# A change to a kernel

A Trainium2 kernel in raw Bass. Each change is traced through the code before it is run; then its result is given, and at the end why.

## The inputs

From the reference program:

~~~python
D_MODEL = 2048
BATCH = 1
SEQ = 512
DEPTH = 1
N_META = 16
MIX_WIDTH = D_MODEL
RWKV_WIDTH = MIX_WIDTH // 2
RWKV_HEAD_DIM = 64
RWKV_HEADS = RWKV_WIDTH // RWKV_HEAD_DIM
RWKV_LORA_W = 64
RWKV_LORA_A = 64
RWKV_SHIFT_COLS = 3 * RWKV_WIDTH + RWKV_LORA_W + RWKV_LORA_A
RWKV_COLS = RWKV_SHIFT_COLS + RWKV_WIDTH
DIFF_WIDTH = MIX_WIDTH - RWKV_WIDTH
DIFF_HEAD_DIM = 64
DIFF_V_DIM = 2 * DIFF_HEAD_DIM
DIFF_HEADS = DIFF_WIDTH // DIFF_V_DIM
DIFF_COLS = 4 * DIFF_WIDTH
IN_COLS = RWKV_COLS + DIFF_COLS
ROPE_THETA = 10000.0
Q_BLOCK = 128
NORM_EPS = 1e-6
GN_EPS = 64e-5
SUBLN_EPS = 1e-5
kernel_name = "hymba_rwkv7_diffattn_hybrid"
_drawn_inputs = setup_inputs
def setup_inputs(seed: int = 0) -> dict:
    key = jax.random.key(seed)
    ks = jax.random.split(key, 24)
    f32 = jnp.float32
    nrm = lambda k, shape, s: jax.random.normal(k, shape, f32) * s
    H, Dh = RWKV_HEADS, RWKV_HEAD_DIM
    return {
        "x": nrm(ks[0], (BATCH, SEQ, D_MODEL), 1.0),
        "meta_tokens": nrm(ks[1], (N_META, D_MODEL), 1.0),
        "pre_norm_w": 1.0 + nrm(ks[2], (DEPTH, D_MODEL), 0.05),
        "w_in": nrm(ks[3], (DEPTH, D_MODEL, IN_COLS), D_MODEL ** -0.5),
        "rwkv_mu": jax.random.uniform(ks[4], (DEPTH, RWKV_SHIFT_COLS), f32, 0.0, 1.0),
        "rwkv_w0": jax.random.uniform(ks[5], (DEPTH, RWKV_WIDTH), f32, -3.0, 1.0),
        "rwkv_w_up": nrm(ks[6], (DEPTH, RWKV_LORA_W, RWKV_WIDTH), 0.1),
        "rwkv_a0": nrm(ks[7], (DEPTH, RWKV_WIDTH), 0.1),
        "rwkv_a_up": nrm(ks[8], (DEPTH, RWKV_LORA_A, RWKV_WIDTH), 0.1),
        "rwkv_k_k": 0.85 + nrm(ks[9], (DEPTH, RWKV_WIDTH), 0.05),
        "rwkv_k_a": 1.0 + nrm(ks[10], (DEPTH, RWKV_WIDTH), 0.05),
        "rwkv_r_k": nrm(ks[11], (DEPTH, H, Dh), 0.1),
        "rwkv_gn_w": 1.0 + nrm(ks[12], (DEPTH, RWKV_WIDTH), 0.05),
        "rwkv_gn_b": nrm(ks[13], (DEPTH, RWKV_WIDTH), 0.01),
        "diff_lam_q1": nrm(ks[14], (DEPTH, DIFF_HEAD_DIM), 0.1),
        "diff_lam_k1": nrm(ks[15], (DEPTH, DIFF_HEAD_DIM), 0.1),
        "diff_lam_q2": nrm(ks[16], (DEPTH, DIFF_HEAD_DIM), 0.1),
        "diff_lam_k2": nrm(ks[17], (DEPTH, DIFF_HEAD_DIM), 0.1),
        "diff_subln_w": 1.0 + nrm(ks[18], (DEPTH, DIFF_V_DIM), 0.05),
        "w_out": nrm(ks[19], (DEPTH, MIX_WIDTH, D_MODEL), MIX_WIDTH ** -0.5),
        "post_norm_w": 1.0 + nrm(ks[20], (DEPTH, D_MODEL), 0.05),
    }
def setup_inputs(seed=0):
    import zlib
    import numpy as np
    out = dict(_drawn_inputs(seed))
    spreads = {}
    factors = {'rwkv_k_k': 200.0,
     'rwkv_gn_b': 35.274,
     'diff_lam_q1': 200.0,
     'diff_subln_w': 9.322,
     'rwkv_a0': 4.271,
     'rwkv_k_a': 3.654,
     'rwkv_gn_w': 3.952,
     'diff_lam_q2': 3.097}
    for name, (base, spread) in spreads.items():
        noise = np.random.default_rng([zlib.crc32(name.encode()), seed]).standard_normal(out[name].shape)
        drawn = base * np.exp(spread * noise) if base else spread * noise
        out[name] = __import__('jax').numpy.asarray(drawn.astype(out[name].dtype))
    for name, factor in factors.items():
        out[name] = (out[name] * factor).astype(out[name].dtype)
    return out
~~~

## The kernel

This version passes the check below. Parts that the changes do not touch are left out, as marked.

~~~python
import math
import numpy as np
import concourse.bass as bass
from concourse import mybir
from contextlib import ExitStack
F32 = mybir.dt.float32
F32R = mybir.dt.float32r
F16 = mybir.dt.float16
ALU = mybir.AluOpType
ACT = mybir.ActivationFunctionType
AX = mybir.AxisListType.X
P = 128
# ... lines 13 to 15 left out
L = SEQ + META
KT = D // P
RW = 1024
NP_ = RW // P
HD = 64
# ... lines 21 to 23 left out
NC = TP // CH
TG = 5
TPX = TG * P
GC = 3
NG = NC // GC
UK = 4
UPT = KT // UK
RING = 4
# ... lines 32 to 37 left out
FULL = {"rwkv": (True, True, True, False), "attn": (False, True, True, False)}
# ... lines 39 to 52 left out
def constants():
# ... lines 54 to 56 left out
    ident = (s == t).astype(np.float32)
# ... lines 58 to 76 left out
    turned = np.where(i % HD < HD // 2, -1.0, 1.0)[:, None]
    rope = np.concatenate([np.cos(ang), turned * np.sin(ang)], 1).astype(np.float32)
    return f32, f16, rope
LEVELS = 6
# ... lines 81 to 87 left out
def hybrid_layer(nc, x, meta_tokens, pre_norm_w, w_in, rwkv_mu, rwkv_w0, rwkv_w_up, rwkv_a0, rwkv_a_up,
# ... lines 89 to 91 left out
    with ctx:
        def sb(name, shape, dt=F32):
            return ctx.enter_context(nc.sbuf_tensor(name, shape, dt))
        def sem(name):
            return ctx.enter_context(nc.semaphore(name))
        hn_hi = sb("hn_hi", [P, KT, L], F32R)
        hn_lo = sb("hn_lo", [P, KT, L], F32R)
        w_raw = sb("w_raw", [P, RING, UK * P])
        w_hi = sb("w_hi", [P, RING, UK * P], F32R)
        w_lo = sb("w_lo", [P, RING, UK * P], F32R)
# ... lines 102 to 122 left out
        arena = sb("arena", [P, ARENA])
# ... lines 124 to 146 left out
        bpad = carve("rwkv", "bpad", NC * P).rearrange("p (c t) -> p c t", c=NC)
        kpad = carve("rwkv", "kpad", NC * P).rearrange("p (c t) -> p c t", c=NC)
        vpad = carve("rwkv", "vpad", NC * P).rearrange("p (c t) -> p c t", c=NC)
        def two(name, n, dt=F32):
            return [carve("rwkv", f"{name}{b}", n, dt) for b in range(2)]
        bk_tok = two("bk_tok", 2 * GC * P)
        v_tok = two("v_tok", GC * P)
        t_t = two("t_t", GC * P)
# ... lines 155 to 168 left out
        ab_hi = carve("rwkv", "ab_hi", GC * P, F16)
        ab_lo = carve("rwkv", "ab_lo", GC * P, F16)
        lv = carve("rwkv", "lv", (LEVELS - 1) * GC * P, F16)
        x16 = carve("rwkv", "x16", GC * P, F16)
        xt16 = carve("rwkv", "xt16", GC * P, F16)
        z16 = carve("rwkv", "z16", GC * P, F16)
# ... lines 175 to 179 left out
        r16 = z16
# ... lines 181 to 222 left out
        ident, ident16 = c32v("ident"), c16v(0)
        inside = c16[:, (1 + LEVELS) * P:]
        level_masks = c16[:, P:(1 + LEVELS) * P].rearrange("p (l t) -> p l t", l=LEVELS)
        tiles = [ctx.enter_context(nc.psum_tensor(f"tile{b}", [P, 1024], F32)) for b in range(2)]
        ma = ctx.enter_context(nc.psum_tensor("ma", [P, 1024], F32))
        mb = ctx.enter_context(nc.psum_tensor("mb", [P, 1024], F32))
        S = {}
        def s(name):
            if name not in S:
                S[name] = sem(name)
# ... lines 233 to 239 stand in the diff
        BONUS_AT = 24
        STAGE_DVE = (4, 5.3, 6, 6.7, 7.6, 9)
        LORA_LAG = 4
        def inv_at(g, step):
            return INV_AT + INV_SPAN * g + INV_SPAN * step / INV_STEPS
        def chain_at(g, step, late):
            if late:
                return LATE_AT + LATE_SPAN * step / CHAIN_STEPS
            return INV_AT + INV_SPAN * (g + 1) + CHAIN_LAG + CHAIN_SPAN * step / CHAIN_STEPS
# ... lines 249 to 252 left out
        def rwkv_work(i, work, gn, stage, group_norm, inverse, chain):
            gens = []
            if gn:
                gens += [chain(i, NG - 1, 1, work, gn), group_norm(i, work)]
            if work == "rwkv":
                gens.append(stage(i, gn))
                for g in range(NG):
                    if g < NG - 1:
                        gens.append(chain(i, g, 0, work, gn))
# ... lines 262 to 270 stand in the diff
            return table[:, at + i:at + i + 1] if isinstance(i, int) else table[:, bass.ds(i + at, 1)]
        def out_banks(n):
            a, b = (tiles[0], tiles[1]) if n % 2 == 0 else (ma, mb)
# ... lines 274 to 281 left out
        def upto(gens, place):
            while True:
                due = [g for g in gens if g[1] is not None and g[1] <= place]
                if not due:
                    return
                g = min(due, key=lambda g: g[1])
                g[1] = next(g[0], None)
# ... lines 289 to 310 left out
        def iterations(eng, body):
            for part in ITER:
# ... lines 313 to 315 left out
                else:
                    lo, hi, proj, work, gn = part
# ... lines 318 to 320 left out
        def _(sp):
# ... lines 322 to 334 left out
            def load_unit(slot, col, rows0):
                src = w_in[0, rows0:rows0 + UK * P, col].rearrange("(k p) c -> p k c", p=P)
                sp.dma_start(w_raw[:, slot, :].rearrange("p (k c) -> p k c", k=UK),
                             src).then_inc(arrived[slot], 16)
# ... lines 339 to 392 left out
                        sp.wait_ge(s("out_made_pool"), h + 1)
                    sp.dma_start(outs[:, t, cols], proj_out[:, t, cols]).then_inc(s("out_stored"), 16)
            sp.wait_ge(s("out_stored"), 16 * 8)
# ... lines 396 to 406 stand in the diff
                                  stop=(kt == KT - 1 and w is w_lo))
                return last
            pe.wait_ge(s("const_in"), 16)
            pe.wait_ge(s("par_in"), 16 * 10)
            nc.tensor.transpose(ma[:, 0:N_PAR], par_rows[0:N_PAR, :], ident[0:N_PAR, 0:N_PAR]
# ... lines 412 to 414 left out
            for k in range(KT + LORA_LAG):
                if k < KT:
# ... lines 417 to 419 left out
                    mm(o[:, EDGE:EDGE + META], xm[0:META, k * P:(k + 1) * P], norm_d[0:META, 4 * P:4 * P + META],
# ... lines 421 to 439 left out
            def gn_pe(i, work):
# ... lines 441 to 446 left out
                mm(mb[:, 0:SEQ], c32v("centre"), ysum, start=True, stop=True).then_inc(s("centre_done"), 1)
# ... lines 448 to 459 left out
            def stage_pe(i, gn):
# ... lines 461 to 464 left out
                if gn:
                    pe.wait_ge(s("inv_taken"), n * NG - NG)
# ... lines 467 to 469 left out
                mm(ma[:, 512:TP], wu, lora[:, 512:TP], start=True, stop=True).then_inc(s("z_done"), 1)
# ... lines 471 to 476 left out
                mm(mb[:, 0:512], au, lora[:, 0:512], start=True, stop=True)
                mm(mb[:, 512:TP], au, lora[:, 512:TP], start=True, stop=True).then_inc(s("a_done"), 1)
# ... lines 479 to 481 left out
                for m in range(TG):
                    last = nc.tensor.transpose(mb[:, m * P:(m + 1) * P], emi[:, m * P:(m + 1) * P], ident)
# ... lines 484 to 487 left out
                if gn:
                    pe.wait_ge(s("y_made"), n - 1)
                mm(mb[:, 0:SEQ], c32v("block"), rkp[:, CH:TP], start=True, stop=True).then_inc(s("bonus_done"), 1)
# ... lines 491 to 536 stand in the diff
                    else:
# ... lines 538 to 573 stand in the diff
                n = groups_so_far(i, g, late)
                for c in range(GC):
                    ch = g * GC + c
                    m = chunks_so_far(i, ch, late)
                    yield chain_at(g, 0.5 + 3 * c, late)
                    if c == 0:
                        pe.wait_ge(s("inv_taken"), n)
                        if late and work == "rwkv":
# ... lines 582 to 593 left out
                    mm(o, ak_t[b][:, c, :], vb, start=(ch == 0), stop=True).then_inc(s("g_done"), 1)
# ... lines 595 to 600 left out
                    mm(o, t_t[b][:, c * P:(c + 1) * P], g_sb, start=True, stop=True).then_inc(s("u_done"), 1)
# ... lines 602 to 604 left out
                    mm(o, bk_tok[b][:, (GC + c) * P:(GC + c + 1) * P], vb, start=False,
                       stop=True).then_inc(s("s_done"), 1)
# ... lines 607 to 610 left out
            def attn_stage_pe(i, gn):
# ... lines 612 to 614 left out
                if gn:
                    pe.wait_ge(s("y_made"), NP_)
                    pe.wait_ge(s("inv_taken"), NP_ * NG)
# ... lines 618 to 622 left out
                nc.tensor.transpose(ma[0:META, 512:512 + P], xr[:, 512:L], ident).then_inc(s("vt_turned"), 1)
            def attn_pe(i, gn):
                n = i - NP_
                for qi in range(4):
# ... lines 627 to 650 left out
                    nc.tensor.transpose(ma[0:META, 512:512 + P], prob[0][:, m * P:m * P + META],
                                        ident).then_inc(s("at_turned"), 1)
# ... lines 653 to 655 left out
                    for m in range(qi + 1):
                        mm(o, vt[:, m * P:(m + 1) * P], attn_t[:, m * P:(m + 1) * P], start=(m == 0), stop=False)
                    m = qi + 1
                    mm(o, vt[0:META, m * P:(m + 1) * P], attn_t[0:META, 4 * P:5 * P], start=False,
                       stop=True).then_inc(s("pv_done"), 1)
                at = attn_at(gn, 3)
                yield at + 12
                pe.wait_ge(s("o_squared"), n * 4)
                pe.wait_ge(s("o_taken"), n * 4)
# ... lines 665 to 671 stand in the diff
                last.then_inc(s("o_turned"), 1)
            def out_feature(n, k, gens=()):
                banks = out_banks(n)
# ... lines 675 to 677 left out
                for t in range(4):
                    y = slice(t * P, (t + 1) * P)
                    mm(banks[t], hn_hi[:, k, y], w_hi[:, k % RING, :], start=(k == 0), stop=False)
                    mm(banks[t], hn_hi[:, k, y], w_lo[:, k % RING, :], start=False, stop=False)
                    last = mm(banks[t], hn_lo[:, k, y], w_hi[:, k % RING, :], start=False, stop=(k == KT - 1))
# ... lines 683 to 685 left out
            def body(i, proj, work, gn):
                gens = rwkv_work(i, work, gn, stage_pe, gn_pe, inv_pe, chain_pe)
                if work == "attn":
                    gens += [attn_stage_pe(i, gn), attn_pe(i, gn)]
                gens = begin(*gens)
                if proj is None:
                    upto(gens, -1)
                    pe.wait_ge(s("tile_freed"), N_TILES)
                    for k in range(KT - 1):
                        out_feature(0, k, gens)
                    upto(gens, 1000)
                    out_feature(0, KT - 1)
                    return
                for k in range(16):
                    q, h = divmod(k, UPT)
                    if proj is not None:
                        u = unit_of(i, k)
                        g = i * 4 + (q + 1)
                        if h == 0 and not (isinstance(i, int) and i == 0 and q == 0):
                            pe.wait_ge(s("tile_freed"), g - 1)
# ... lines 706 to 712 stand in the diff
                upto(gens, 1000)
            iterations(pe, body)
            pe.wait_ge(s("o_made"), NP_)
# ... lines 716 to 721 left out
        def _(act):
            A = nc.scalar.activation
            steps = Steps(act, "act_step")
            def split_hi(u, slot, turn):
                act.wait_ge(arrived[slot], turn * 16)
                if not (isinstance(u, int) and u < RING):
                    act.wait_ge(s("unit_used"), u - (RING - 1))
                nc.scalar.copy(w_hi[:, slot, :], w_raw[:, slot, :]).then_inc(s("hi_done"), 1)
            for n, t in enumerate((4, 0, 1, 2, 3)):
# ... lines 731 to 735 left out
                A(junk[0:rows, :], v, ACT.Square, accum_out=norm_s[0:rows, t:t + 1]).then_inc(s("norm_sq"), 1)
# ... lines 737 to 749 left out
            A(lam_s[:, 2:4], lam_s[:, 0:2], ACT.Exp).then_inc(s("lam_exp"), 1)
            act.wait_ge(s("unit_used"), UPT)
            act.wait_ge(s("zeroed"), 1)
            A(lora[:, PAD:TP], tiles[0][:, EDGE:EDGE + L], ACT.Copy, scale=om_mu[:, 24:25]).then_inc(s("lora_base"), 1)
            act.wait_ge(s("tile_freed"), 1)
            A(lora[0:HD, PAD:TP], lora[0:HD, PAD:TP], ACT.Tanh).then_inc(s("lora_made"), 1)
            def swap_halves(f):
                swap, src, w = ((q_swap, xk, SEQ), (k_swap, xv, L))[f]
                for rows in range(0, P, HD // 2):
                    other = rows ^ (HD // 2)
                    A(swap[rows:rows + HD // 2, 0:w], src[other:other + HD // 2, 0:w],
                      ACT.Copy).then_inc(s("swapped"), 1)
            def tile_act(i, proj, work, gn):
                if proj == "rwkv":
                    for q, (xt, mu) in enumerate(((xk, 8), (xv, 16), (xr, 0))):
                        yield 16 * q + 15.5
                        act.wait_ge(s("unit_used"), i * 16 + (8 + 4 * q))
                        if work == "rwkv":
                            act.wait_ge(s("bonus_taken" if q == 1 else "pads_made"), i)
# ... lines 769 to 778 left out
                A(tanh_g[:], tiles[0][:, 0:SEQ], ACT.Tanh, scale=0.5).then_inc(s("gate_tanh"), 1)
            def gn_act(i, work):
# ... lines 781 to 784 left out
                A(t512, mb[:, 0:SEQ], ACT.Copy).then_inc(s("centre_taken"), 1)
                A(t512b, mb[:, 0:SEQ], ACT.Square).then_inc(s("centre_taken"), 1)
                yield GN_AT + 6
                act.wait_ge(s("gn_powed"), n)
                A(t512b.rearrange("p (m d) -> p m d", d=HD), gn_pow.unsqueeze(2).broadcast_to([P, 8, HD]),
                  ACT.Copy).then_inc(s("gn_spread"), 1)
            def stage_act(i, gn):
# ... lines 792 to 796 left out
                A(rkp[:, 0:TP], xk[:], ACT.Square, scale=column(par, PC["k_k"], i - 1)).then_inc(s("sq_made"), 1)
# ... lines 798 to 800 left out
                A(tmp[:, PAD:TP], ma[:, PAD:TP], ACT.Tanh, scale=0.5,
# ... lines 802 to 805 left out
                A(tha, mb[:, 0:TP], ACT.Tanh, scale=0.5, bias=column(half_a0, 0, i - 1)).then_inc(s("a_made"), 1)
                yield 3
                act.wait_ge(s("kk_powed"), n)
                A(emi.rearrange("p (m d) -> p m d", d=HD), kk_pow.unsqueeze(2).broadcast_to([P, 2 * TG, HD]),
                  ACT.Copy).then_inc(s("kk_spread"), 1)
# ... lines 811 to 816 stand in the diff
                yield 5
                act.wait_ge(s("tile_freed"), i * 4 - 1)
                for h in range(2):
                    A(vpad[h * HD:(h + 1) * HD, :, h * CH:(h + 1) * CH],
                      xv[h * HD:(h + 1) * HD, :].rearrange("p (c t) -> p c t", c=NC),
                      ACT.Copy).then_inc(s("vpad_made"), 1)
                yield 14.5
# ... lines 824 to 829 stand in the diff
                    act.wait_ge(s("y_made"), n - 1)
                act.wait_ge(s("tile_freed"), i * 4 + 1)
                A(gate2[:], gate[:], ACT.Copy).then_inc(s("gate_moved"), 1)
            def inv_act(i, g):
# ... lines 834 to 855 stand in the diff
                    ch = g * GC + c
                    m = chunks_so_far(i, ch, late)
                    yield chain_at(g, 0.8 + 3 * c, late)
                    if ch == 0:
                        act.wait_ge(s("ends_made"), i)
# ... lines 861 to 863 left out
                    A(state0, state, ACT.Copy, scale=w_end[:, ch:ch + 1]).then_inc(s("s_scaled"), 1)
# ... lines 865 to 868 left out
                A(ysum[:, lo:lo + w], mb[:, 512 + GC * CH - w:512 + GC * CH], ACT.Copy).then_inc(s("y_taken"), 1)
            def attn_act(i, gn):
# ... lines 871 to 880 left out
                A(vt[:, 0:SEQ], ma[:, 0:SEQ], ACT.Copy).then_inc(s("vt_taken"), 1)
                A(vt[0:META, 512:512 + P], ma[0:META, 512:512 + P], ACT.Copy).then_inc(s("vt_taken"), 1)
# ... lines 883 to 887 left out
                A(gate2[:], gate[:], ACT.Copy).then_inc(s("gate_moved"), 1)
                for qi in range(4):
# ... lines 890 to 902 left out
                    A(attn_t[0:META, 512:512 + P], ma[0:META, 512:512 + P], ACT.Copy).then_inc(s("at_taken"), 1)
                    yield base + 11.5
                    act.wait_ge(s("o_taken"), c)
                    A(o_sq[:, qi * P:(qi + 1) * P], o_sb[:, qi * P:(qi + 1) * P], ACT.Square).then_inc(s("o_squared"), 1)
# ... lines 907 to 909 left out
                A(at_bc.rearrange("p (m d) -> p m d", d=P), at_pow.unsqueeze(2).broadcast_to([P, 4, P]),
                  ACT.Copy).then_inc(s("o_spread"), 1)
            def split_y_act():
                act.wait_ge(s("unit_used"), UPT * N_TILES)
                for k in range(KT):
                    yield max(4 * k - 7, -1) if k < KT - 1 else 200
                    act.wait_ge(s("y_made" if k < NP_ else "o_made"), k % NP_ + 1)
                    A(hn_hi[:, k, 0:SEQ], ymix[:, k, :], ACT.Copy).then_inc(s("y_hi"), 1)
            def body(i, proj, work, gn):
                gens = rwkv_work(i, work, gn, stage_act, gn_act, inv_act, chain_act)
# ... lines 920 to 925 left out
                gens = begin(*gens)
# ... lines 927 to 942 left out
            for h in range(2):
                v = proj_out[:, 3, h * (D // 2):(h + 1) * (D // 2)]
                A(v, v, ACT.Copy, scale=sq_tot[:, 7:8]).then_inc(s("out_scaled"), 1)
        @block.gpsimd
        def _(pool):
            T = nc.gpsimd.tensor_tensor
            def split_lo(u, slot):
                pool.wait_ge(s("hi_done"), u + 1)
                T(w_lo[:, slot, :], w_raw[:, slot, :], w_hi[:, slot, :].bitcast(F32),
                  ALU.subtract).then_inc(s("lo_done"), 1)
# ... lines 953 to 961 left out
            def powed(done, out_, in_, w, name, n):
                pool.wait_ge(s(done), n)
# ... lines 964 to 973 left out
            def body(i, proj, work, gn):
                gens = []
# ... lines 976 to 981 left out
                gens = begin(*gens)
# ... lines 983 to 997 left out
        def _(dve):
            V = nc.vector
            steps = Steps(dve, "dve_step")
            TT, STT, TS = V.tensor_tensor, V.scalar_tensor_tensor, V.tensor_scalar
            for n, t in enumerate((4, 0, 1, 2, 3)):
                rows = P if t < 4 else META
                dve.wait_ge(s("norm_sq"), n + 1)
                TS(norm_s[0:rows, 5 + t:6 + t], norm_s[0:rows, t:t + 1], 1.0 / D, EPS, ALU.mult,
                   ALU.add).then_inc(s("norm_var"), 1)
# ... lines 1007 to 1013 left out
            V.tensor_copy(par[:], ma[:, 0:N_PAR]).then_inc(s("par_made"), 1)
# ... lines 1015 to 1021 left out
            for k in range(KT):
                dve.wait_ge(s("hn_hi_made"), k + 1)
                o = (ma, mb)[k % 2]
                STT(hn_lo[:, k, :], o[:, EDGE:EDGE + L], par[:, PC["pre"] + k:PC["pre"] + k + 1],
                    hn_hi[:, k, :].bitcast(F32), ALU.mult, ALU.subtract).then_inc(s("hn_lo_made"), 1)
            dve.wait_ge(s("const16_in"), 16)
            dve.wait_ge(s("lam_in"), 64)
            for n in range(2):
                steps(TT(lam_p, lam_in[:, 2 * n * HD:(2 * n + 1) * HD], lam_in[:, (2 * n + 1) * HD:(2 * n + 2) * HD],
                         ALU.mult))
                V.reduce_sum(lam_s[:, n:n + 1], lam_p, AX).then_inc(s("lam_dots"), 1)
# ... lines 1033 to 1045 left out
            V.memset(ew3[:, :, 0:1], 1.0).then_inc(s("zeroed"), 1)
            dve.wait_ge(s("lora_base"), 1)
            STT(lora[:, PAD + 1:TP], tiles[0][:, EDGE:EDGE + L - 1], par[:, PC["mu_l"]:PC["mu_l"] + 1],
                lora[:, PAD + 1:TP], ALU.mult, ALU.add).then_inc(s("tile_freed"), 1)
            def tile_dve(i, proj, work, gn):
                for q in range(3):
# ... lines 1052 to 1054 left out
                    if proj == "rwkv":
                        dve.wait_ge(s("x_based"), i * 3 + (q + 1))
                        STT(xt[:, PAD + 1:TP], o[:, EDGE:EDGE + L - 1], column(par, (8, 16, 0)[q], i),
                            xt[:, PAD + 1:TP], ALU.mult, ALU.add).then_inc(s("tile_freed"), 1)
                    else:
                        dve.wait_ge(s("unit_used"), i * 16 + (8 + 4 * q))
                        if work == "rwkv":
                            dve.wait_ge(s("bonus_taken" if q == 1 else "pads_made"), NP_)
                            dve.wait_ge(s("vpad_made"), 2 * NP_)
# ... lines 1064 to 1068 left out
                        full = FULL[proj][q]
                        n, at = (L, EDGE) if full else (SEQ, 0)
                        V.tensor_copy(xt[:, 0:n], o[:, at:at + n]).then_inc(s("tile_freed"), 1)
                yield 63.6
                dve.wait_ge(s("gate_tanh"), i + 1)
                STT(gate[:], tanh_g[:], 1.0, tiles[0][:, 0:SEQ], ALU.add, ALU.mult).then_inc(s("tile_freed"), 1)
            def gn_dve(i, work):
# ... lines 1076 to 1078 left out
                TS(gn_small, mb[:, 512:520], GN_EPS, None, ALU.add).then_inc(s("var_taken"), 1)
# ... lines 1080 to 1086 left out
                dst = mixed(i - 2)
# ... lines 1088 to 1090 left out
                STT(dst, gate2[:], 0.5, t512, ALU.mult, ALU.mult).then_inc(s("y_made"), 1)
            def stage_dve(i, gn):
# ... lines 1093 to 1099 left out
                V.tensor_tensor_scan(tmp[:, 0:TP], inside, tmp[:, 0:TP], 0.0, ALU.mult,
                                     ALU.add).then_inc(s("cum_made"), 1)
# ... lines 1102 to 1113 left out
                dve.wait_ge(s("e_made"), n * 2)
# ... lines 1115 to 1130 left out
                TT(rc, c3(xr), e1, ALU.mult).then_inc(s("pads_made"), 1)
                yield BONUS_AT + 0.5
                dve.wait_ge(s("bonus_done"), n)
                TT(mixed(i - 1), mb[:, 0:SEQ], xv[:, CH:TP], ALU.mult).then_inc(s("bonus_taken"), 1)
# ... lines 1135 to 1138 left out
                V.memset(state, 0.0).then_inc(s("state_zeroed"), 1)
            def inv_dve(i, g):
                b = g % 2
                n = groups_so_far(i, g)
                W = GC * P
                g3 = lambda v: v.rearrange("p (c t) -> p c t", c=GC)
                ma3 = ma[:, 0:GC * 256].rearrange("p (c t) -> p c t", c=GC)[:, :, 0:P + CH]
# ... lines 1146 to 1159 stand in the diff
                ab32 = ab_in[b]
# ... lines 1161 to 1194 stand in the diff
                    m = chunks_so_far(i, ch, late)
                    yield chain_at(g, 0.8 + 3 * c, late)
                    dve.wait_ge(s("g_done"), m)
                    V.tensor_copy(g_sb, mb[:, 0:P]).then_inc(s("g_taken"), 1)
                    yield chain_at(g, 1.8 + 3 * c, late)
                    dve.wait_ge(s("u_done"), m)
                    V.tensor_copy(u_sb, mb[:, 0:P]).then_inc(s("u_taken"), 1)
                    yield chain_at(g, 2.8 + 3 * c, late)
                    dve.wait_ge(s("s_done"), m)
                    dve.wait_ge(s("s_scaled"), m)
                    STT(state, mb[:, 0:P], w_end[:, ch:ch + 1], state0, ALU.mult, ALU.add).then_inc(s("s_taken"), 1)
            def attn_dve(i, gn):
# ... lines 1207 to 1209 left out
                if gn:
                    dve.wait_ge(s("s_taken"), NP_ * NC)
                    dve.wait_ge(s("y_taken"), NP_ * NG)
# ... lines 1213 to 1219 stand in the diff
                steps.quiet(TT(rt1[:, 0:SEQ], xk[:, 0:SEQ], cos_t[:, META:L], ALU.mult))
                dve.wait_ge(s("swapped"), n * 8 - 4)
# ... lines 1222 to 1228 stand in the diff
                steps(TT(k_swap, k_swap, sin_t, ALU.mult))
                TT(kr, rt1, k_swap, ALU.add).then_inc(s("roped"), 1)
                for qi in range(4):
                    base = attn_at(gn, qi)
                    c = n * 4 + (qi - 3)
                    at = EDGE if qi == 3 else 0
                    width = META + (qi + 1) * P
                    for m, o in ((0, ma), (1, mb)):
# ... lines 1237 to 1239 left out
                        steps(TT(d, d, c32v("causal"), ALU.add))
                        steps(V.reduce_max(at_max[:, m:m + 1], o[:, at:at + width], AX))
# ... lines 1242 to 1245 left out
                    steps(V.reciprocal(at_inv, at_sum))
                    steps(TT(at_inv[:, 1:2], at_inv[:, 1:2], lam[:], ALU.mult))
                    steps(TS(prob[1][:, 0:width], prob[1][:, 0:width], at_inv[:, 1:2], None, ALU.mult))
                    STT(prob[0][:, 0:width], prob[0][:, 0:width], at_inv[:, 0:1], prob[1][:, 0:width], ALU.mult,
                        ALU.subtract).then_inc(s("combined"), 1)
                    yield base + 11
                    dve.wait_ge(s("pv_done"), c)
                    V.tensor_copy(o_sb[:, qi * P:(qi + 1) * P], mb[:, 0:P]).then_inc(s("o_taken"), 1)
                at = attn_at(gn, 3)
# ... lines 1255 to 1261 stand in the diff
                STT(mixed(i - 1), gate2[:], gate_sub[:], o_sb, ALU.mult, ALU.mult).then_inc(s("o_made"), 1)
            def split_y_dve():
                for k in range(KT):
                    yield max(4 * k - 7, -1) + 0.1 if k < KT - 1 else 200
                    dve.wait_ge(s("y_hi"), k + 1)
                    TT(hn_lo[:, k, 0:SEQ], ymix[:, k, :], hn_hi[:, k, 0:SEQ].bitcast(F32),
                       ALU.subtract).then_inc(s("y_lo"), 1)
            def body(i, proj, work, gn):
                gens = rwkv_work(i, work, gn, stage_dve, gn_dve, inv_dve, chain_dve)
                if work == "attn":
                    gens.append(attn_dve(i, gn))
                gens.append(tile_dve(i, proj, work, gn) if proj is not None else split_y_dve())
                upto(begin(*gens), 1000)
# ... lines 1275 to 1278 left out
            for n in range(4):
                cols = slice(n * SEQ, (n + 1) * SEQ)
                for t in range(4):
                    dve.wait_ge(s("out_sq"), 4 * n + t + 1)
                    TT(proj_out[:, t, cols], out_banks(n)[t], post_b[:, cols], ALU.mult).then_inc(s("out_taken"), 1)
            steps(V.reduce_sum(sq_tot[:, 0:4], sq_sum.rearrange("p (t n) -> p t n", n=4), AX))
            TS(sq_tot[:, 0:4], sq_tot[:, 0:4], 1.0 / D, EPS, ALU.mult, ALU.add).then_inc(s("tot_made"), 1)
# ... lines 1286 to 1288 left out
            for h in range(2):
                for t in range(3):
                    cols = slice(h * (D // 2), (h + 1) * (D // 2))
                    STT(proj_out[:, t, cols], proj_out[:, t, cols], sq_tot[:, 4 + t:5 + t], x_again[t][:, cols],
                        ALU.mult, ALU.add).then_inc(s("out_made"), 1)
# ... lines 1294 to 1310 left out
~~~

## The check

Each version is built for the chip and then run in the instruction-level simulator with its race detector on. The run must end, and the outputs must be finite and agree with the reference within bounds. A version can fail by a data race, a semaphore race, a deadlock, NaN or inf, wrong values, a read of memory that it has not written, or a refusal by the build. The simulator fills memory that was never written with NaN and refuses most reads of bytes that still belong to an earlier tile.

## Change 1, to the kernel above

~~~diff
--- before.py
+++ after.py
@@ -233,7 +233,7 @@
             return S[name]
         arrived = [sem(f"arrived{b}") for b in range(RING)]
         block = ctx.enter_context(nc.Block())
-        INV_AT, INV_SPAN, INV_STEPS = 11, 17.5, 19
+        INV_AT, INV_SPAN, INV_STEPS = 12.5, 17, 15.2
         CHAIN_LAG, CHAIN_SPAN, CHAIN_STEPS = 0.5, 16, 11
         LATE_AT, LATE_SPAN = 4.5, 8
         GN_AT = 12
@@ -262,9 +262,9 @@
                     gens.append(inverse(i, g))
             return gens
         def attn_stage_at(gn):
-            return 24 if gn else 1
+            return 24 if gn else 0
         def attn_at(gn, qi):
-            return 28 + 11 * qi if gn else 6 + 14 * qi
+            return 27.5 + 10.8 * qi if gn else 6.5 + 13 * qi
         def mixed(i):
             return ymix[:, i, :] if isinstance(i, int) else ymix[:, bass.ds(i, 1), :].rearrange("p a t -> p (a t)")
         def column(table, at, i):
@@ -396,11 +396,13 @@
         @block.tensor
         def _(pe):
             mm = nc.tensor.matmul
-            def feature_tile(o, slot, h, kk_, full):
+            def feature_tile(o, slot, h, kk_, full, gens=(), place=0):
                 kt = h * UK + kk_
                 cols = slice(kk_ * P, (kk_ + 1) * P)
                 parts = (((EDGE, 0, L // 2), (512, L // 2, L // 2)) if full else ((0, META, SEQ),))
-                for w, t in ((w_hi, hn_hi), (w_hi, hn_lo), (w_lo, hn_hi)):
+                for part, (w, t) in enumerate(((w_hi, hn_hi), (w_hi, hn_lo), (w_lo, hn_hi))):
+                    if part:
+                        upto(gens, place - 1 + part / 3)
                     for at, tok, n in parts:
                         last = mm(o[:, at:at + n], w[:, slot, cols], t[:, kt, tok:tok + n],
                                   start=(kt == 0 and w is w_hi and t is hn_hi),
@@ -491,46 +493,32 @@
             def inv_pe(i, g):
                 n = groups_so_far(i, g)
                 cs = [g * GC + c for c in range(GC)]
+                bl = lambda v, c: v[:, c * P:(c + 1) * P]
+                bank = lambda k, c: ma[:, k * 512 + c * P:k * 512 + (c + 1) * P]
                 yield inv_at(g, 0)
                 if g == 0:
                     pe.wait_ge(s("bk_made"), i)
+                    pe.wait_ge(s("pads_made"), i)
                     pe.wait_ge(s("z_tanh"), i)
-                for c in range(GC):
-                    last = nc.tensor.transpose(ma[:, 512 + c * P:512 + (c + 1) * P], kpad[:, cs[c], :], ident)
-                last.then_inc(s("k_turned"), 1)
-                yield inv_at(g, 0.5)
-                if g == 0:
-                    pe.wait_ge(s("vpad_made"), i * 2)
                 else:
                     pe.wait_ge(s("inv_taken"), n - 1)
-                for c in range(GC):
-                    last = nc.tensor.transpose(ma[:, c * P:(c + 1) * P], bpad[:, cs[c], :], ident)
-                last.then_inc(s("b_turned"), 1)
-                yield inv_at(g, 1)
-                pe.wait_ge(s("k_taken"), n)
-                for c in range(GC):
-                    last = nc.tensor.transpose(ma[:, 512 + c * P:512 + (c + 1) * P], vpad[:, cs[c], :], ident)
-                last.then_inc(s("v_turned"), 1)
-                for f, (pad, done, taken_) in enumerate(((bpad, "ab_done", "v_taken"), (kpad, "kb_done", "ab_taken"))):
-                    yield inv_at(g, 2 + f)
-                    pe.wait_ge(s(taken_), n)
-                    if f == 0:
-                        pe.wait_ge(s("b_taken"), n)
-                        if g == 0:
-                            pe.wait_ge(s("pads_made"), i)
+                for f, (pad, done) in enumerate(((bpad, "ab_done"), (kpad, "kb_done"))):
+                    if f:
+                        yield inv_at(g, 1)
+                        pe.wait_ge(s("ab_taken"), n)
                     for c in range(GC):
                         last = mm(ma[:, c * 256:c * 256 + P + CH], pad[:, cs[c], :], apad_r[:, cs[c], :],
                                   start=True, stop=True)
                     last.then_inc(s(done), 1)
-                yield inv_at(g, 5)
+                yield inv_at(g, 2.2)
                 pe.wait_ge(s("kb_taken"), n)
                 pe.wait_ge(s("first_made"), n)
-                bl = lambda v, c: v[:, c * P:(c + 1) * P]
                 for c in range(GC):
-                    last = mm(ma[:, c * P:(c + 1) * P], bl(xt16, c), ident16, start=True, stop=True)
+                    last = mm(bank(0, c), bl(xt16, c), ident16, start=True, stop=True)
                 last.then_inc(s("t0_done"), 1)
+                turns = ((bpad, "b_turned", "b_taken"), (kpad, "k_turned", "k_taken"), (vpad, "v_turned", "v_taken"))
                 for l in range(1, LEVELS):
-                    yield inv_at(g, 4 + 2 * l)
+                    yield inv_at(g, 1.2 + 2 * l)
                     if l == 1:
                         pe.wait_ge(s("t0_taken"), n)
                         pe.wait_ge(s("levels_made"), n)
@@ -538,36 +526,37 @@
                         pe.wait_ge(s("x_taken"), n * 5 + (l - 1 - 5))
                         pe.wait_ge(s("xt_taken"), n * 5 + (l - 1 - 5))
                     for c in range(GC):
-                        last = mm(ma[:, 512 + c * P:512 + (c + 1) * P],
-                                  bl(lv, (l - 1) * GC + c), bl(x16, c), start=True, stop=True)
+                        last = mm(bank(1, c), bl(lv, (l - 1) * GC + c), bl(x16, c), start=True, stop=True)
                     last.then_inc(s("zz_done"), 1)
-                    yield inv_at(g, 5 + 2 * l)
+                    if l <= 3:
+                        pad, turned, _ = turns[l - 1]
+                        if g == 0 and l == 3:
+                            pe.wait_ge(s("vpad_made"), i * 2)
+                        for c in range(GC):
+                            last = nc.tensor.transpose(bank(0, c), pad[:, cs[c], :], ident)
+                        last.then_inc(s(turned), 1)
+                    yield inv_at(g, 2.2 + 2 * l)
                     pe.wait_ge(s("zz_taken"), n * 5 + (l - 5))
                     for c in range(GC):
-                        last = mm(ma[:, 512 + c * P:512 + (c + 1) * P], bl(z16, c), bl(xt16, c),
-                                  start=True, stop=True)
-                    if l == LEVELS - 1:
-                        last.then_inc(s("t_done"), 1)
-                        continue
+                        last = mm(bank(1, c), bl(z16, c), bl(xt16, c), start=True, stop=True)
+                    last.then_inc(s("xt_done"), 1)
+                    if l <= 3:
+                        pe.wait_ge(s(turns[l - 1][2]), n)
                     for c in range(GC):
-                        last = mm(ma[:, c * P:(c + 1) * P], bl(xt16, c), bl(z16, c), start=True, stop=True)
-                    last.then_inc(s("t_done"), 1)
-                yield inv_at(g, 16)
+                        last = mm(bank(0, c), bl(xt16, c), bl(z16, c), start=True, stop=True)
+                    last.then_inc(s("x_done"), 1)
+                yield inv_at(g, 13.2)
                 pe.wait_ge(s("xt_taken"), n * 5)
-                for c in range(GC):
-                    last = mm(ma[:, c * P:(c + 1) * P], bl(xt16, c), ident16, start=True, stop=True)
-                last.then_inc(s("xx_done"), 1)
-                yield inv_at(g, 17)
                 pe.wait_ge(s("x_taken"), n * 5)
                 for c in range(GC):
-                    o = ma[:, 512 + c * P:512 + (c + 1) * P]
-                    mm(o, bl(ab_hi, c), bl(x16, c), start=True, stop=False)
-                    last = mm(o, bl(ab_lo, c), bl(x16, c), start=False, stop=True)
+                    mm(bank(1, c), bl(ab_hi, c), bl(x16, c), start=True, stop=False)
+                    last = mm(bank(1, c), bl(ab_lo, c), bl(x16, c), start=False, stop=True)
                 last.then_inc(s("r_done"), 1)
-                yield inv_at(g, 18)
+                yield inv_at(g, 14.2)
                 pe.wait_ge(s("r_taken"), n)
                 for c in range(GC):
-                    last = mm(ma[:, c * P:(c + 1) * P], bl(r16, c), bl(xt16, c), start=True, stop=True)
+                    mm(bank(0, c), bl(x16, c), ident16, start=True, stop=False)
+                    last = mm(bank(0, c), bl(r16, c), bl(xt16, c), start=False, stop=True)
                 last.then_inc(s("inv_done"), 1)
             def chain_pe(i, g, late, work, gn):
                 b = g % 2
@@ -665,7 +654,7 @@
                 for m in range(4):
                     last = mm(mb[:, 512 + m:513 + m], o_sq[:, m * P:(m + 1) * P], c32v("mean"), start=True, stop=True)
                 last.then_inc(s("ovar_done"), 1)
-                yield at + 14
+                yield at + 15
                 pe.wait_ge(s("o_spread"), n)
                 for m in range(4):
                     last = nc.tensor.transpose(ma[:, m * P:(m + 1) * P], at_bc[:, m * P:(m + 1) * P], ident)
@@ -706,7 +695,7 @@
                         pe.wait_ge(s("lo_done"), u + 1)
                     for c in range(UK):
                         if proj is not None:
-                            last = feature_tile(tiles[(q + 1) % 2], h, h, c, FULL[proj][q])
+                            last = feature_tile(tiles[(q + 1) % 2], h, h, c, FULL[proj][q], gens, k * UK + c)
                             if c == UK - 1:
                                 last.then_inc(s("unit_used"), 1)
                         upto(gens, k * UK + c)
@@ -811,6 +800,8 @@
                 yield 4
                 act.wait_ge(s("cum_made"), n)
                 act.wait_ge(s("kk_turned"), n)
+                if gn:
+                    act.wait_ge(s("ends_made"), n - 1)
                 cum = tmp[:, 0:TP]
                 A(emi[:, 0:TP], cum, ACT.Exp, scale=-1.0).then_inc(s("e_made"), 1)
                 A(ew3[:, :, 1:], cum.rearrange("p (c t) -> p c t", c=NC), ACT.Exp).then_inc(s("e_made"), 1)
@@ -824,6 +815,7 @@
                 if gn:
                     act.wait_ge(s("s_taken"), n * NC - NC)
                     act.wait_ge(s("s_scaled"), n * NC - NC)
+                act.wait_ge(s("e_made"), n * 2)
                 A(w_end, ew3[:, :, CH], ACT.Copy).then_inc(s("ends_made"), 1)
                 yield GN_AT + 12
                 if gn:
@@ -834,22 +826,22 @@
                 b = g % 2
                 n = groups_so_far(i, g)
                 W = GC * P
-                yield inv_at(g, 0.5)
-                act.wait_ge(s("b_turned"), n)
-                if g == 2 or not (isinstance(i, int) and i == 1):
-                    act.wait_ge(s("s_done"), n * GC - (1, 3, 2)[g] * GC)
-                A(bk_tok[b][:, 0:W], ma[:, 0:W], ACT.Copy).then_inc(s("b_taken"), 1)
-                yield inv_at(g, 5.5)
+                yield inv_at(g, 2.7)
                 act.wait_ge(s("t0_done"), n)
                 A(x16, ma[:, 0:W], ACT.Copy).then_inc(s("t0_taken"), 1)
+                turns = ((bk_tok[b][:, 0:W], "b_turned", "b_taken"), (bk_tok[b][:, W:2 * W], "k_turned", "k_taken"),
+                         (v_tok[b], "v_turned", "v_taken"))
                 for l in range(1, LEVELS):
-                    yield inv_at(g, 5.5 + 2 * l)
-                    if l < LEVELS - 1:
-                        act.wait_ge(s("t_done"), n * 5 + (l - 5))
-                        A(x16, ma[:, 0:W], ACT.Copy).then_inc(s("x_taken"), 1)
-                yield inv_at(g, 16.5)
-                act.wait_ge(s("xx_done"), n)
-                A(x16, ma[:, 0:W], ACT.Copy).then_inc(s("x_taken"), 1)
+                    if l <= 3:
+                        yield inv_at(g, 1.7 + 2 * l)
+                        dst, turned, taken_ = turns[l - 1]
+                        act.wait_ge(s(turned), n)
+                        if l == 1 and (g == 2 or not (isinstance(i, int) and i == 1)):
+                            act.wait_ge(s("s_done"), n * GC - (1, 3, 2)[g] * GC)
+                        A(dst, ma[:, 0:W], ACT.Copy).then_inc(s(taken_), 1)
+                    yield inv_at(g, 2.7 + 2 * l)
+                    act.wait_ge(s("x_done"), n * 5 + (l - 5))
+                    A(x16, ma[:, 0:W], ACT.Copy).then_inc(s("x_taken"), 1)
             def chain_act(i, g, late, work, gn):
                 n = groups_so_far(i, g, late)
                 for c in range(GC):
@@ -1146,14 +1138,6 @@
                 at = C32["strict"][0]
                 masks = c32[:, at:at + P + CH].unsqueeze(1).broadcast_to([P, GC, P + CH])
                 yield inv_at(g, 0.5)
-                dve.wait_ge(s("k_turned"), n)
-                if g == 2 or not (isinstance(i, int) and i == 1):
-                    dve.wait_ge(s("s_done"), n * GC - (1, 3, 2)[g] * GC)
-                V.tensor_copy(bk_tok[b][:, W:2 * W], ma[:, 512:512 + W]).then_inc(s("k_taken"), 1)
-                yield inv_at(g, 1.5)
-                dve.wait_ge(s("v_turned"), n)
-                V.tensor_copy(v_tok[b], ma[:, 512:512 + W]).then_inc(s("v_taken"), 1)
-                yield inv_at(g, 2.5)
                 dve.wait_ge(s("ab_done"), n)
                 TT(b_in[b], ma3, masks, ALU.mult).then_inc(s("ab_taken"), 1)
                 dve.wait_ge(s("ab_taken"), n)
@@ -1161,34 +1145,34 @@
                 steps(V.tensor_copy(g3(ab_hi), ab32))
                 l4 = lv.rearrange("p (l c t) -> p l c t", l=LEVELS - 1, c=GC)
                 level = lambda l, o: TT(o, g3(ab_hi), level_masks[:, l, :].unsqueeze(1).broadcast_to([P, GC, P]),
-                                     ALU.mult)
+                                        ALU.mult)
                 steps(level(0, g3(xt16)))
                 TT(g3(xt16), g3(xt16), ident16.unsqueeze(1).broadcast_to([P, GC, P]),
                    ALU.add).then_inc(s("first_made"), 1)
-                yield inv_at(g, 3.5)
+                yield inv_at(g, 1.5)
                 dve.wait_ge(s("kb_done"), n)
                 TT(k_in[b], ma3, masks, ALU.mult).then_inc(s("kb_taken"), 1)
-                yield inv_at(g, 4.5)
+                yield inv_at(g, 2.3)
                 for l in range(1, LEVELS):
                     level(l, l4[:, l - 1])
                 TT(g3(ab_lo), ab32, g3(ab_hi), ALU.subtract).then_inc(s("levels_made"), 1)
                 for l in range(1, LEVELS):
-                    yield inv_at(g, 4.5 + 2 * l)
+                    yield inv_at(g, 1.7 + 2 * l)
                     dve.wait_ge(s("zz_done"), n * 5 + (l - 5))
                     TT(g3(z16), g3(ma[:, 512:512 + W]), ident16.unsqueeze(1).broadcast_to([P, GC, P]),
                        ALU.add).then_inc(s("zz_taken"), 1)
-                    yield inv_at(g, 5.5 + 2 * l)
-                    dve.wait_ge(s("t_done"), n * 5 + (l - 5))
+                    yield inv_at(g, 2.7 + 2 * l)
+                    dve.wait_ge(s("xt_done"), n * 5 + (l - 5))
                     V.tensor_copy(xt16, ma[:, 512:512 + W]).then_inc(s("xt_taken"), 1)
-                yield inv_at(g, 17)
+                yield inv_at(g, 13.3)
                 dve.wait_ge(s("x_taken"), n * 5)
                 steps(TT(ab32, ident16.unsqueeze(1).broadcast_to([P, GC, P]), g3(x16), ALU.subtract))
-                yield inv_at(g, 17.5)
+                yield inv_at(g, 13.7)
                 dve.wait_ge(s("r_done"), n)
                 TT(g3(r16), g3(ma[:, 512:512 + W]), ab32, ALU.add).then_inc(s("r_taken"), 1)
-                yield inv_at(g, 18.5)
+                yield inv_at(g, 14.7)
                 dve.wait_ge(s("inv_done"), n)
-                TT(t_t[b], ma[:, 0:W], xt16, ALU.add).then_inc(s("inv_taken"), 1)
+                V.tensor_copy(t_t[b], ma[:, 0:W]).then_inc(s("inv_taken"), 1)
             def chain_dve(i, g, late, work, gn):
                 for c in range(GC):
                     ch = g * GC + c
@@ -1213,7 +1197,7 @@
                     V.memset(qpad[0][HD:P, :], 0.0)
                     V.memset(qpad[1][0:HD, :], 0.0).then_inc(s("arena_freed"), 1)
                     dve.wait_ge(s("rope_in"), 32)
-                yield at + 0.5
+                yield at - 0.3
                 if not gn:
                     dve.wait_ge(s("roped"), n * 2 - 2)
                 dve.wait_ge(s("tile_freed"), i * 4 - 1)
@@ -1222,7 +1206,7 @@
                 steps(TT(q_swap, q_swap, sin_t[:, META:L], ALU.mult))
                 TT(qpad[0][0:HD, :], rt1[0:HD, 0:SEQ], q_swap[0:HD, :], ALU.add)
                 TT(qpad[1][HD:P, :], rt1[HD:P, 0:SEQ], q_swap[HD:P, :], ALU.add).then_inc(s("roped"), 1)
-                yield at + 1.5
+                yield at + 0.2
                 dve.wait_ge(s("roped"), n * 2 - 1)
                 steps.quiet(TT(rt1, xv[:, 0:L], cos_t, ALU.mult))
                 dve.wait_ge(s("swapped"), n * 8)
@@ -1255,7 +1239,7 @@
                 yield at + 12.5
                 dve.wait_ge(s("ovar_done"), n)
                 TS(at_var, mb[:, 512:516], SUB_EPS, None, ALU.add).then_inc(s("ovar_taken"), 1)
-                yield at + 14.5
+                yield at + 15.5
                 dve.wait_ge(s("o_turned"), n)
                 steps(TT(o_sb, o_sb, ma[:, 0:SEQ], ALU.mult))
                 dve.wait_ge(s("gate_moved"), i)
~~~

### Trace

1. Hunks in order.
 - Schedule constants: `INV_AT, INV_SPAN, INV_STEPS`, `attn_stage_at`, `attn_at`; places only.
 - `feature_tile`: takes `gens, place` and calls `upto` between its three passes; the caller passes `k * UK + c`.
 - `inv_pe`: the three transposes move from before `ab` into levels 1 to 3, in bank 0 of `ma`. `t_done` splits into `xt_done` and `x_done`, `xx_done` goes, and the last sum accumulates `x16` in PSUM.
 - `attn_pe`: a place moves from 14 to 15.
 - `stage_act`: new waits on `ends_made` and `e_made`.
 - `inv_act`: copies `bk_tok[b]` and `v_tok[b]` in levels 1 to 3, and `x16` on `x_done`.
 - `inv_dve`: loses the k and v copies with their `s_done` wait; `xt16` is copied on `xt_done`; `t_t` is a plain copy.
 - `attn_dve`: three places move.

2. Schedule. `inv_at(g, 0)` is 12.5, 29.5 and 46.5 for g = 0, 1, 2. The last DVE place is 46.5 + 17*14.7/15.2 = 62.94, below `yield 63.6`. Early chains start near 30 and 47 and span 16, with the step-0.5 start adding 0.73. PE calls `upto` at `place - 2/3`, `place - 1/3` and `place`; these rise, and `feature_tile` issues on the same PE queue. Work interleaved inside a feature tile addresses `ma`/`mb` in the printed generators, while the tile accumulates in `tiles[...]`. A `first_mm` clear is confined to the bank it writes (the Trainium skill, PSUM page), so the tile's sums survive. Nothing fails here.

3. `ma` at the start of a group. With P = 128 and CH = 64, `ma[:, c * 256:c * 256 + P + CH]` covers columns 0–191, 256–447 and 512–703, hence both banks. Does anything still read them? For g > 0 PE waits `inv_taken` at n − 1, the last DVE read of bank 0; bank 1 was last read before `r_taken`, which PE already waited for. For g = 0 with `gn`, `stage_pe` waits `inv_taken` at `n * NG - NG`. `kb` follows `ab_taken`, and `t0` follows `kb_taken`. Closed.

4. Bank 0 in the levels. At l = 1 PE waits `t0_taken`, issues `zz` into bank 1, then transposes `bpad` into bank 0. ACT copies it and raises `b_taken`; PE waits `turns[0][2]` before the `x` product writes bank 0. At l = 2, `x_taken` at n*5 − 4 frees bank 0 before the `kpad` transpose; l = 3 is the same for `vpad`. At l = 4 and 5 there is no transpose, and the level's `x_taken` wait covers the bank. ACT reads bank 0 while DVE reads bank 1, so the banks are separate. Closed.

5. Semaphore counts. Each group gives 5 each of `zz_done`, `xt_done`, `x_done`, `xt_taken` and `x_taken`. For n = 1: DVE waits `xt_done` 1 at l = 1, 3 at l = 3 and 5 at l = 5; ACT waits `x_done` likewise. PE at l = 2 needs `x_taken` 1, and after the loop 5. All are met with no shortfall.

6. The removed DVE `s_done` wait. DVE now writes `b_in[b]` and `k_in[b]` after `ab_done`/`kb_done` only. Could the chain that last used that half (chain g − 2 for g = 2) still read it? By the printed places its PE work precedes the new group's `ab` (chain 0 ends at about 46.5 − 0.5 for its last step, 9.5 or less of 11, so earlier), and the Trainium skill says matmuls start and complete in program order. `ab_done` therefore implies those reads ended. `bk_tok` and `v_tok` are covered by the ACT wait at l = 1, and `t_t` by the chain through `b_taken` to `inv_done`. The chain's operand reads are partly left out; on the printed lines this closes.

7. Who reads and writes `xt16` within one level? PE issues:
 `last = mm(bank(1, c), bl(z16, c), bl(xt16, c), start=True, stop=True)` for c = 0..2, then `last.then_inc(s("xt_done"), 1)`, then for l ≤ 3 `pe.wait_ge(s(turns[l - 1][2]), n)`, then `mm(bank(0, c), bl(xt16, c), bl(z16, c), ...)` for c = 0..2, then `x_done`.
 DVE does `dve.wait_ge(s("xt_done"), n * 5 + (l - 5))` and at once `V.tensor_copy(xt16, ma[:, 512:512 + W]).then_inc(s("xt_taken"), 1)`.
 Is there any wait that makes DVE hold its write until the second product has read `xt16`? DVE does not wait on `x_done` in this loop. Before the change `t_done` came after both products; now the increment sits between them.

8. First trip, n = 1, l = 1. `xt_done` becomes 1 after three products. DVE may then overwrite all 384 columns of `xt16`. PE may at that moment be waiting for `b_taken` 1, or issuing three matmuls whose stationary operand is `xt16`. Neither order is enforced. If DVE comes first, `x` is formed from the new `xt16` with the old `z16`. The printed `carve("rwkv", "xt16", GC * P, F16)` is a single buffer, and both sides use that name. Middle trip l = 3: the same, with `v_taken` in between. Last trip l = 5: no wait between, but DVE can still start during the second set. The finding stands in every level of every group.

9. Are `z16` and `x16` exposed likewise? `z16` is rewritten at the next `zz_done`, which PE issues after the `x` products, so in-order completion closes it. `x16` is rewritten on `x_done`, after the `zz` matmuls that read it. After the loop, `r16 = z16` is written after `r_done`. Both close.

10. The final sum. `mm(bank(0, c), bl(x16, c), ident16, start=True, stop=False)` then `r16` with `xt16`, `start=False`. The groups for c = 0, 1, 2 open and close one after another, in disjoint columns of bank 0, so a later clear cannot hit an open group. Algebraically `x16ᵀ + r16ᵀ·xt16` replaces `xt16 + r16ᵀ·xt16`, and the residual was taken for `x16`. Operands are all f16. Sound.

11. Remaining hunks. `e_made` at `n * 2` before `w_end` is a wait on ACT's own earlier writes of `ew3`; `ends_made` at n − 1 is from the prior iteration, earlier in ACT's queue. Neither can block. `at + 15` for PE precedes `at + 15.5` for DVE.

12. Weighing. The only fault found is step 8: a DVE write of `xt16` unordered with PE's reads of the same bytes. It arises in the first group, long before any output comparison, and the absence of an ordering holds on every schedule. Wrong values could also follow, but the race detector should meet the conflict first. The forecast is a data race.

Verdict before the run: it fails with a data race (chance of passing: 4 in 100).

### Result

The version failed with a data race.

~~~text
RaceCondition: Single-core race (core 0)
WRITE(arena) without proper synchronization with prior op READ(arena) which is PE instruction #672, but this WRITE is only synchronized with PE instructions through #671.
Prior Instruction I-1486 :  PE Matmult wait:S[b_taken]>=1 out=[dt.float32@ma_set:[[1024, 128], [1, 128]]] in=[dt.float16@arena_set+31980:[[32368, 128], [1, 128]], dt.float16@arena_set+31596:[[32368, 128], [1, 128]]] start_tensor_calc=True stop_tensor_calc=True tile_size=(128, 128) tile_position=(0, 0) 
Current Instruction I-7589 : DVE TensorCopy wait:S[xt_done]>=1 out=[dt.float16@arena_set+31596:[[32368, 128], [1, 384]]] in=[dt.float32@ma_set+512:[[1024, 128], [1, 384]]]  update:S[xt_taken]++1
~~~

## Trying a fix

Steps 7 and 8 found this: PE #672, on `wait:S[b_taken]>=1`, is the first `bank(0, c)` product reading `xt16` at `arena_set+31596`; the DVE copy I-7589, on `xt_done>=1`, covers PE only through #671. The copy must also wait for the level's `x_done`.

~~~diff
--- before.py
+++ after.py
@@ -1164,4 +1164,5 @@
                     yield inv_at(g, 2.7 + 2 * l)
                     dve.wait_ge(s("xt_done"), n * 5 + (l - 5))
+                    dve.wait_ge(s("x_done"), n * 5 + (l - 5))
                     V.tensor_copy(xt16, ma[:, 512:512 + W]).then_inc(s("xt_taken"), 1)
                 yield inv_at(g, 13.3)
~~~

`x_done` rises once per level, after both products, so at count `n * 5 + (l - 5)` every read of the old `xt16` has ended. PE raises it at step 2.2 + 2l, needing only ACT's copy at 1.7 + 2l, before DVE's 2.7 + 2l; no waiting cycle appears. Later increments follow the counted ones in PE order. The remaining risk is a hidden fault in left-out arena carving or the moved attention places. Chance of passing: 87 in 100.

The patched version passed the check.

The pass confirms the cause and the added wait; the patched version was not run on a chip. It cures the fault, since `xt16` may be overwritten only after both sets have read it. It gives up the overlap of that copy with the `x` products, and the `xt_done` wait is now implied. "needing only ACT's copy" is false: PE also needs DVE's write of `z16`, for which it waits in `pe.wait_ge(s("zz_taken"), n * 5 + (l - 5))`, and at l = 4 and 5 there is no such copy by ACT. No cycle follows, because DVE raises `zz_taken` before it reaches the added wait.

## Why change 1 failed

The deciding rule, from the Trainium skill's overview page, is that engines are ordered only by semaphores. The passing kernel raised `t_done` after both sets (the last level had one set), and DVE waited for it before it wrote `xt16`. A chip is exposed too: DVE may overwrite `xt16` while PE waits for `b_taken`.

The trace in hindsight. The forecast was right. Steps 7 and 8 decided it. Step 6 rested partly on left-out chain lines when it closed the DVE `s_done` wait that was removed. The patched version does not restore that wait and passed, so the simulator met no fault there on its schedule. The accumulation in step 10 also stayed as the change wrote it and agreed with the reference within bounds. The pass speaks for the simulator only.

To carry over. When one completion semaphore is split in two between instruction sets that share an operand, check for each consumer that overwrites that operand whether its new wait covers the last read and not only the result it copies.
